# Transformer layers with retention, paged attention and pooling for prompt and samples

A Trainium2 kernel in Tile, and a series of changes to it. Each change is traced through the code, then its result is given.

The kernel runs `depth` layers over 512 prompt tokens, held as four tiles in `mix`, and 32 sample tokens. Each layer normalises its tokens, projects them with weights split into a high and a low part, applies retention, windowed pooling and attention over paged keys and values, and projects the gated mix back onto the residual. The work is written as Python generators, and `_Plan.run` picks the next step by earliest start and priority, so that the code emits PE, ACT, DVE and POOL instructions in the order planned and `manual_schedule` keeps it. Credits in `RES` stand for the slots of each counted tag, with two for the one `att` slot of two banks: a step takes them before it names a tile, and `X.put` gives them back. Semaphore waits come from tracked accesses to the tiles, and a slot passes to the next tile of its tag only after all accesses to the earlier one.

## The inputs

The reference program's inputs, by name, type and shape:

~~~text
x_prompt: float32 [1, 512, 1024]
x_sample: float32 [8, 4, 1024]
cache_k: float32 [2, 160, 128, 6, 64]
cache_v: float32 [2, 160, 128, 6, 64]
state_ret: float32 [2, 8, 6, 64, 64]
state_pool: float32 [2, 8, 15, 256]
page_table: int32 [8, 16]
norm_w: float32 [2, 1024]
w_in: float32 [2, 1024, 3584]
w_out: float32 [2, 1024, 1024]
ret_gn_w: float32 [2, 384]
q_norm_w: float32 [2, 64]
k_norm_w: float32 [2, 64]
pool_w: float32 [2, 4, 64, 64]
pool_b: float32 [2, 4, 64]
pool_scale: float32 [2, 256]
~~~

## The kernel

This version passes the check below. Parts that the changes do not touch are left out, as marked.

~~~python
import math
from contextlib import ExitStack
import numpy as np
import concourse.bass as bass
import concourse.tile as tile
from concourse import mybir
from concourse._compat import with_exitstack
F32 = mybir.dt.float32
F32R = mybir.dt.float32r
I32 = mybir.dt.int32
AF = mybir.ActivationFunctionType
OP = mybir.AluOpType
AX = mybir.AxisListType.X
PSUM = bass.MemoryType.PSUM
D = 1024
SEQ = 512
NS = 32
NTOK = SEQ + NS
NB = 8
NQ = 4
H = 6
HD = 64
PAST = 2048
PAGES = 16
PAGE = 128
BLOCKS = 8
EPS = 1e-6
BIG = 1e30
PBUF = 15
UW = PBUF + SEQ + NB * (PBUF + NQ)
U0S = PBUF + SEQ
WINDOWS = (2, 4, 8, 16)
COLS = {"rq": (0, 384), "rk": (384, 384), "rv": (768, 384), "rg": (1152, 384),
        "mq": (1536, 384), "mk": (1920, 384), "mv": (2304, 384), "mg": (2688, 384),
        "pu": (3072, 256), "pg": (3328, 256)}
WIDE = ["mq", "mk", "mv", "mg", "rq", "rk", "rv", "rg", "o0", "o1"]
NARROW = ["pu", "pg", "o2"]
TOKENS = ["mq", "mv", "mk", "rq", "rv", "rk", "o0", "o1", "o2"]
OUTC = {"o0": (0, 384), "o1": (384, 384), "o2": (768, 256)}
CST = {}
# ... lines 41 to 85 left out
_CONST = _constants()
RES = {"acc": 2, "tr": 2, "att": 2, "dec": 1, "pv": 1, "qk": 3, "t1": 2, "t2": 1, "dP": 1,
       "dPT": 1, "P": 2, "PT": 2, "whl": 5, "wraw": 4, "pk": 4, "pv_": 4, "qT": 1, "kT": 1, "kl": 1, "tv": 1, "pt": 1,
       "tabs": 1, "s2": 1, "ks": 1, "kTs": 1, "oPT": 1, "On": 1, "vst": 1, "kst": 1}
SHAPES = {"qk": 384, "t1": 384, "t2": 384, "dP": 256, "dPT": 256, "P": 512, "PT": 512,
          "wraw": 768, "pk": 768, "pv_": 768, "qT": 3072, "kT": 3072, "kl": 1536, "tv": 1536, "pt": 1536, "tabs": 768,
          "s2": UW, "ks": 384, "kTs": 96, "oPT": 128, "On": 512, "vst": 384, "kst": 384}
SP_PRIO = 2
class _Plan:
    HOP = 0.12
    def __init__(self):
        self.free = {e: 0.0 for e in ("PE", "ACT", "DVE", "POOL", "SP")}
        self.dma_free = 0.0
        self.done = {}
        self.res = {k: [0.0] * n for k, n in RES.items()}
        self.tasks = []
        self.seq = 0
        self.now = 0.0
        self.engine = None
        self.stage = 0
        self.dur = 0.0
        self.late = []
    def spawn(self, gen, prio=5, at=None):
        self.seq += 1
        t = {"gen": gen, "prio": (prio, self.seq), "ready": self.now if at is None else at}
        t["want"] = next(gen)
        self.tasks.append(t)
    def use(self, engine, us):
        assert engine == self.engine, (engine, self.engine)
        self.dur += us
    def flag(self, *key, at=None):
        self.late.append(("flag", key, at))
    def put(self, name, n=1, at=None):
        self.late.append(("put", name, n, at))
    def dma(self, kb, issue=0.6):
        self.dur += issue
        self.dma_free = max(self.dma_free, self.now + issue) + kb / 350.0
        return self.dma_free + 1.9
# ... lines 124 to 145 left out
    def run(self):
        while self.tasks:
            best = None
            for t in self.tasks:
                s = self._start(t)
                if s is not None and (best is None or (s[0], t["prio"]) < best[0]):
                    best = ((s[0], t["prio"]), s[1], t)
            assert best is not None, [(t["prio"], t["want"]) for t in self.tasks]
            (self.now, _), self.engine, t = best
            for name in t["want"][2]:
                r = self.res[name]
                r.remove(min(r))
            self.dur, self.late = 0.0, []
            self.stage += 1
            try:
                t["want"] = next(t["gen"])
            except StopIteration:
                self.tasks.remove(t)
            end = self.now + self.dur
            self.free[self.engine] = max(self.free[self.engine], end)
            t["ready"] = end + self.HOP
            for what, *x in self.late:
                if what == "flag":
                    self.done[x[0]] = end + self.HOP if x[1] is None else x[1]
                else:
                    self.res[x[0]] += [end + self.HOP if x[2] is None else x[2]] * x[1]
def R(engines, keys=(), get=()):
    return engines, tuple(keys), tuple(get)
class _Timed:
    def __init__(self, plan, name, eng):
        self.plan, self.name, self.eng, self.last = plan, name, eng, None
    @staticmethod
    def _span(x):
        lo = x.offset % x.ap[0][0]
        return x.tensor.name, lo, lo + sum(st * (n - 1) for st, n in x.ap[1:])
# ... lines 181 to 210 left out
def trunk(ctx, tc, depth, xp, xs, kv, sret, spool, pt, nrow, lpar, w384, w256, cst, y0,
          o_yp, o_ys, o_kp, o_vp, o_ks, o_vs, o_rp, o_rs, o_pp, o_ps):
    nc = tc.nc
    S = nc.sync
    X = _Plan()
    V, A, G = _Timed(X, "DVE", nc.vector), _Timed(X, "ACT", nc.scalar), _Timed(X, "POOL", nc.gpsimd)
    const = ctx.enter_context(tc.tile_pool(name="const", bufs=1))
    work = ctx.enter_context(tc.tile_pool(name="work", bufs=1))
    psum = ctx.enter_context(tc.tile_pool(name="psum", bufs=1, space=PSUM))
    E = mybir.EngineType
    ctx.enter_context(tc.manual_schedule(engines={E.PE, E.Activation, E.DVE, E.Pool}))
    def sb(shape, name, bufs, tag=None, dt=F32):
        return work.tile(shape, dt, name=name, tag=tag or name, bufs=bufs)
    def buf(tag):
        if tag == "whl":
            return sb([128, 2, 768], tag, RES[tag], dt=F32R)
        if tag == "kl":
            return sb([128, SHAPES[tag]], tag, RES[tag], dt=F32R)
        if tag in ("vst", "kst", "oPT"):
            return sb([96, SHAPES[tag]], tag, RES[tag], dt=F32R)
        return sb([128, SHAPES[tag]], tag, RES[tag])
    def ps(tag):
        if tag == "att":
            return psum.tile([128, 2, 512], F32, name=tag, tag=tag, bufs=1)
        return psum.tile([128, 512], F32, name=tag, tag=tag, bufs=RES[tag])
    def mm(out, lhsT, rhs, start=True, stop=True):
        nc.tensor.matmul(out, lhsT, rhs, start=start, stop=stop)
        columns = max(rhs.free_size(), lhsT.free_size()) * (4 if lhsT.dtype == F32 else 1)
        beside = out.offset >= out.ap[0][0]
        X.use("PE", 0.03 if beside else 0.002 + columns * 0.000417)
    def tr(out, in_, n):
        nc.tensor.transpose(out, in_, ident[:n, :n])
        X.use("PE", 0.107 if n > 32 else 0.06)
    def copy(out, in_):
        {"ACT": A.copy, "DVE": V.tensor_copy, "POOL": G.tensor_copy}[X.engine](out, in_)
    def add2(out, in0, in1, op):
        {"POOL": G, "DVE": V}[X.engine].tensor_tensor(out=out, in0=in0, in1=in1, op=op)
# ... lines 248 to 255 left out
    mix = const.tile([128, 8, SEQ], F32, name="mix")
    mixs = const.tile([128, 8, NS], F32, name="mixs")
    def ytile(t, c0=0, W=D):
        return mix[:, c0 // 128:(c0 + W) // 128, t * 128:(t + 1) * 128]
    def col3(x):
        return x.rearrange("p (k c) -> p k c", c=128)
    def heads(x):
        return x.rearrange("p (h e) -> p h e", h=H)
    ctile = const.tile([128, _CONST.shape[1]], F32, name="cst")
    ptt = const.tile([1, NB * PAGES], I32, name="ptt")
    def C(name):
        a, b = CST[name]
        return ctile[:, a:b]
# ... lines 269 to 273 left out
    hm = C("hmask")
    hmb = hm[:, :, None].to_broadcast([128, H, HD])
    XT = const.tile([128, 8, 2, NTOK], F32R, name="XT")
    X32 = const.tile([128, 8, NS], F32, name="X32")
    mhalf = const.tile([128, 8], F32, name="mhalf")
    qblk = const.tile([128, 3, NB, 32], F32, name="qblk")
    Sst = [const.tile([128, 3, 128], F32, name=f"Sst{i}") for i in range(2)]
    def rsq(out, x, n, rows, scale, eps=EPS):
        G.tensor_scalar(out, x, scale, eps, op0=OP.mult, op1=OP.add)
        G.tensor_tensor(out=out, in0=out, in1=mhalf[:rows, :n], op=OP.pow)
    order = ["mq", "mv", "mk", "pu", "pg", "mg", "rq", "rv", "rk", "rg", "o0", "o1", "o2"]
    chunks = [(l, n) for l in range(depth) for n in order]
    wt, raws, readers = {}, {}, {}
    def width(n):
        return 384 if n in WIDE else 256
    def slices(n):
        return (3, 2, 1, 0) if n[0] == "o" else (0, 1, 2, 3)
    def raw_tag(ci, s_):
        return "pk" if ci == 0 and s_ > 1 else "wraw"
    def read_raw(ci, s_):
        readers[ci, s_] -= 1
        if not readers[ci, s_]:
            X.put(raw_tag(ci, s_))
    def load_weights():
        for ci, (l, n) in enumerate(chunks):
            W = width(n)
            src = w384[l, WIDE.index(n)] if n in WIDE else w256[l, NARROW.index(n)]
            for s_ in slices(n):
                tag = raw_tag(ci, s_)
                yield R("SP", (), [tag])
                raw = raws[ci, s_] = buf(tag)
                S.dma_start(raw[:, :2 * W], src[s_])
                readers[ci, s_] = 2 if n in TOKENS else 1
                X.flag("raw", ci, s_, at=X.dma(W))
                X.flag("issued", ci, s_)
    def split_weights():
        for ci, (l, n) in enumerate(chunks):
            W2 = 2 * width(n)
            for s_ in slices(n):
                yield R("ACT", [("raw", ci, s_)], ["whl"])
                hl = wt[ci, s_] = buf("whl")
                A.copy(hl[:, 0, :W2], raws[ci, s_][:, :W2])
                def low(hl=hl, W2=W2, ci=ci, s_=s_):
                    yield R("DVE|POOL")
                    add2(hl[:, 1, :W2], raws[ci, s_][:, :W2], hl[:, 0, :W2].bitcast(F32), OP.subtract)
                    read_raw(ci, s_)
                    X.flag("w", ci, s_)
                X.spawn(low(), 4, X.now + X.dur + X.HOP)
    PASSES = ((0, 0), (1, 0), (0, 1))
    KS_IN = list(range(8))
    KS_OUT = [6, 7, 4, 5, 2, 3, 0, 1]
    def tok_piece(ci, n, t, a, ks, i):
        W = width(n)
        k = ks[i]
        w0, w1 = (wt[ci, k // 2][:, lo, (k % 2) * W:(k % 2 + 1) * W] for lo in range(2))
        for j, (xl, wl) in enumerate(PASSES):
            mm(a[:, :W], XT[:, k, xl, t * 128:(t + 1) * 128], w1 if wl else w0,
               start=i == 0 and j == 0, stop=i == 7 and j == 2)
    def feat_piece(ci, n, f, half, a, ks, i):
        W = width(n)
# ... lines 334 to 339 left out
    def chunk(ci, outs, ks=KS_IN):
        for oi_, (piece, keys, post) in enumerate(outs):
            for i in range(0, 8, 2):
                s_ = ks[i] // 2
                yield R("PE", [("w", ci, s_)] + ([] if i else list(keys)), [] if i else ["acc"])
                if i == 0:
                    a = ps("acc")
                piece(a, ks, i)
                piece(a, ks, i + 1)
                if oi_ == len(outs) - 1:
                    X.put("whl")
            X.spawn(post(a), 1, X.now + X.dur + X.HOP)
    def sample_piece(ci, n, x, keys, post):
        half = width(n) // 2
        order_ = slices(n)
        yield R("PE", [("raw", ci, s_) for s_ in order_] + list(keys), ["dec"])
        a = ps("dec")
        for s_ in order_:
            for d in range(2):
                for m in range(2):
                    p0 = 64 * d + NS * m
                    mm(a[p0:p0 + NS, :half], x[:, 2 * s_ + d, :], raws[ci, s_][:, (2 * d + m) * half:][:, :half],
                       start=s_ == order_[0], stop=s_ == order_[3])
            read_raw(ci, s_)
        X.spawn(post(a), 1, X.now + X.dur + X.HOP)
    kvt = {}
    def load_pages(part):
        tag = ("pk", "pv_")[part]
        for l in range(depth):
            for g in range(2):
                for n in range(BLOCKS):
                    for j in range(4):
                        yield R("SP", [("ptt",)], [tag])
                        if j == 0:
                            c = (g * BLOCKS + n) * 8
                            _, pages = nc.values_load_multi_w_load_instructions(
                                ptt[0:1, c:c + 8], engines=[mybir.EngineType.SP], min_val=0, max_val=159,
                                skip_runtime_bounds_check_because="page numbers lie in the pool")
                            X.dur += 0.29
                        t_ = kvt[l, g, n, j, part] = buf(tag).rearrange("p (h f) -> p h f", h=2)
                        for half in range(2):
                            S.dma_start(t_[:, half],
                                        kv[l][bass.ds(pages[2 * j + half], 1), :, part * 384:(part + 1) * 384]
                                        .rearrange("o p f -> (o p) f"))
                            X.flag("kv", l, g, n, j, part, half, at=X.dma(196, 0.56))
    def rmsnorm(l, t, L):
        rows = 128 if t < 4 else NS
        tag = ("qT", "kT", "tv", "tv", "PT")[t]
        st = sb([128, 3], "rst", 4)
        if t == 4:
            yield R("SP", [("ys", l)], ["P", "P"])
            x = [buf("P")[:rows] for _ in range(2)]
            for half in range(2):
                S.dma_start(x[half], (xs if l == 0 else y0[SEQ:, :])[:, half * 512:half * 512 + 512])
                X.flag("xs", l, at=X.dma(64))
            x = [col3(h) for h in x]
            yield R("ACT", [("xs", l)], [tag, tag])
            xn = [buf(tag)[:rows] for _ in range(2)]
            for half in range(2):
                A.activation(col3(xn[half]), x[half], AF.Square, accum_out=st[:rows, half:half + 1])
            yield R("POOL")
            G.tensor_tensor(out=st[:rows, 0:1], in0=st[:rows, 0:1], in1=st[:rows, 1:2], op=OP.add)
        else:
            x = ytile(t)
            yield R("ACT", [("y", l, t)], [tag])
            xn = buf(tag)[:, :D]
            A.activation(col3(xn), x, AF.Square, accum_out=st[:, 0:1])
            x, xn = ([v[:, 0:4], v[:, 4:8]] for v in (x, col3(xn)))
            xn = [v.rearrange("p k c -> p (k c)") for v in xn]
            yield R("POOL")
        rsq(st[:rows, 2:3], st[:rows, 0:1], 1, rows, 1.0 / D)
        c0 = t * 128
        left = [2]
        def turned(half):
            yield R("PE", [("cst0",)], ["tr"])
            p = ps("tr")
            for i in range(4):
                tr(p[:, i * rows:(i + 1) * rows], xn[half][:, i * 128:(i + 1) * 128], rows)
            left[0] -= 1
            if t == 4 or not left[0]:
                X.put(tag)
            pv = p[:, :4 * rows].rearrange("p (k n) -> p k n", k=4)
            ksl = slice(half * 4, half * 4 + 4)
            yield R("ACT")
            A.copy(XT[:, ksl, 0, c0:c0 + rows], pv)
            if t == 4:
                A.copy(X32[:, ksl, :], pv)
            yield R("DVE")
            V.tensor_tensor(out=XT[:, ksl, 1, c0:c0 + rows], in0=pv,
                            in1=XT[:, ksl, 0, c0:c0 + rows].bitcast(F32), op=OP.subtract)
            X.put("tr")
            X.flag("x", l, t, half)
        row = col3(L["rowp"][:rows, :D])
        for half in range(2):
            if half == 0 or t == 0:
                yield R("DVE", [("rowp", l)])
            V.scalar_tensor_tensor(col3(xn[half]), x[half], st[:rows, 2:3], row[:, half * 4:half * 4 + 4],
                                   op0=OP.mult, op1=OP.mult)
            if t == 4:
                X.put("P")
            X.spawn(turned(half), 0, X.now + X.dur + X.HOP)
        if t == 4:
            X.flag("normed", l)
    def join_sample(a, out, W):
        half = W // 2
        yield R("ACT", (), ["t2"])
        t_ = buf("t2")
        A.copy(t_[:64, :half], a[64:128, :half])
        yield R("DVE")
        for m in range(2):
# ... lines 450 to 453 left out
    def projected(a, dst, t, Ct, St, scale=None):
# ... lines 455 to 460 left out
        if scale is None:
# ... lines 462 to 465 left out
            else:
                yield R("ACT")
                sq = dst
                A.activation(d3, s3, AF.Square)
        yield R("DVE", (), ["t1", "t2"])
        t1, t2 = heads(buf("t1")[:rows]), heads(buf("t2")[:rows])
        V.tensor_tensor(out=t1, in0=s3, in1=Ct[:rows][:, None, :].to_broadcast([rows, H, HD]), op=OP.mult)
        sa = St[:rows, 0:32][:, None, :].to_broadcast([rows, H, 32])
        sb_ = St[:rows, 32:64][:, None, :].to_broadcast([rows, H, 32])
        V.tensor_tensor(out=t2[:, :, 0:32], in0=s3[:, :, 32:64], in1=sa, op=OP.mult)
        V.tensor_tensor(out=t2[:, :, 32:64], in0=s3[:, :, 0:32], in1=sb_, op=OP.mult)
        if t < 4:
            X.put("acc")
        if scale is None:
            st = sb([128, 2, 8], "qst", 2)
            V.tensor_reduce(out=st[:rows, 0, :H], in_=heads(sq[:rows]), axis=AX, op=OP.add)
            if t == 4:
                X.put("t1")
            yield R("POOL")
            rsq(st[:rows, 1, :H], st[:rows, 0, :H], H, rows, 1.0 / HD)
            scale = st[:rows, 1, :H]
            yield R("DVE")
            V.tensor_tensor(out=t1, in0=t1, in1=t2, op=OP.add)
        else:
            yield R("DVE|POOL")
            add2(t1, t1, t2, OP.add)
            yield R("DVE")
        V.tensor_tensor(out=d3, in0=t1, in1=scale[:, :, None].to_broadcast([rows, H, HD]), op=OP.mult)
        X.put("t1")
        X.put("t2")
# ... lines 496 to 558 left out
    def head_pick(pv_, out):
# ... lines 560 to 562 left out
        X.put("pv")
    def to_mix(o_, mul, keys=()):
        yield R("PE", keys, ["tr"])
        p = ps("tr")
# ... lines 567 to 571 left out
    def group_norm(on, n):
# ... lines 573 to 579 left out
        def scaled(by, op):
            o3 = on[:, :n * HD].rearrange("p (h e) -> p h e", h=n)
            V.tensor_tensor(out=o3, in0=o3, in1=by.to_broadcast([128, n, HD]), op=op)
# ... lines 583 to 589 left out
        def deviation():
            yield R("POOL")
            rsq(st[:, 1, :n, 0], st[:, 0, :n, 1], n, 128, 1.0)
            X.flag(*key)
        X.spawn(deviation(), 1, X.now + X.dur + X.HOP)
        yield R("DVE")
        scaled(st[:, 0, :n, 0:1], OP.subtract)
        yield R("DVE", [key])
        scaled(st[:, 1, :n, 0:1], OP.mult)
    def layer(l):
        ci = l * len(order)
        L = {}
        def parameters():
            yield R("SP", (), ["pt"])
            rowp = L["rowp"] = buf("pt")
            S.dma_start(rowp[:, :D], nrow[l:l + 1, :D].to_broadcast([128, D]))
            X.flag("rowp", l, at=X.dma(512))
            X.flag("rowp issued", l)
            yield R("SP", [("cst1 issued",)])
            S.dma_start(rowp[:, D:D + 256], nrow[l:l + 1, D:].to_broadcast([128, 256]))
            X.flag("rowq", l, at=X.dma(128))
            yield from tables(0)
            yield from tables(1)
            yield R("DVE", [("normed", l)])
            X.put("pt")
        def scales():
            yield R("SP", [("rowq", l)])
            par = L["par"] = sb([128, 7 + 256], "par", 1)
            S.dma_start(par, lpar[l])
            X.flag("par", l, at=X.dma(132))
            yield R("DVE", [("par", l)])
            gnw = L["gnw"] = sb([128, 3], "gnw", 1)
            V.tensor_scalar(gnw, par[:, 0:3], 0.5, None, op0=OP.mult)
            psc = L["psc"] = sb([128, 4], "psc", 1)
            V.tensor_scalar(psc[:, 0:2], par[:, 5:7], 0.5, None, op0=OP.mult)
            V.tensor_tensor(out=psc[:, 2:4], in0=psc[:, 0:2], in1=par[:, 3:5], op=OP.mult)
            X.flag("consts", l)
        def tables(i):
            yield R("DVE", [("rowp", l), ("rowq", l), ("cst1",)], ["tabs"])
            tabs = L["tabs", i] = buf("tabs")[:, :10 * HD].rearrange("p (j t e) -> p j t e", j=2, t=5)
            for j, base in enumerate((cos, sin)):
                c0 = D + 128 * i + 64 * j
                V.scalar_tensor_tensor(tabs[:, j], base, (0.125, 1.0)[i],
                                       L["rowp"][:, c0:c0 + 64][:, None, :].to_broadcast([128, 5, HD]),
                                       op0=OP.mult, op1=OP.mult)
            X.flag("tabs", l, i)
        def row_max(src, g, col):
            V.tensor_reduce(out=L["stat"][g][:, 0, col:col + 1], in_=src, axis=AX, op=OP.max, negate=True)
        def row_exp(P, src, g, col):
            st = L["stat"][g]
            A.activation(P, src, AF.Exp, bias=st[:, 0, col:col + 1], accum_out=st[:, 1, col:col + 1])
        def unit(g, n):
            keys = [[("kv", l, g, n, j, part, half) for j in range(4) for half in range(2)] for part in range(2)]
# ... lines 643 to 652 left out
            P, PT = buf("dP"), buf("dPT")
# ... lines 654 to 678 left out
        def own_unit(g):
# ... lines 680 to 693 left out
            P = buf("dP")[:, :NS]
# ... lines 695 to 700 left out
            PT = buf("oPT")
# ... lines 702 to 709 left out
        def own_units():
            for g in range(2):
                yield from own_unit(g)
            X.put("vst")
        def combine(g):
# ... lines 715 to 737 left out
            yield R("DVE")
            V.tensor_tensor(out=c_[:, 3, :], in0=c_[:, 2, :], in1=st[:, 1, :], op=OP.mult)
            V.tensor_reduce(out=c_[:, 4, 1:2], in_=c_[:, 3, :], axis=AX, op=OP.add)
            V.reciprocal(c_[:, 4, 2:3], c_[:, 4, 1:2])
            V.tensor_scalar(c_[:, 2, :], c_[:, 2, :], c_[:, 4, 2:3], 0.5, op0=OP.mult, op1=OP.mult)
            V.tensor_tensor(out=On, in0=On, in1=c_[:, 2, 0:8, None].to_broadcast([128, 8, HD]), op=OP.mult)
            o_ = sb([128, HD], "row", 2)
            V.tensor_reduce(out=o_, in_=On.rearrange("p n e -> p e n"), axis=AX, op=OP.add)
            X.flag("comb", l, g)
            V.scalar_tensor_tensor(o_, L["own"][g], c_[:, 2, 8:9], o_, op0=OP.mult, op1=OP.add)
            def mul(p, hs):
                m_ = mixs[hs, 3:6, 16 * g:16 * g + 16].rearrange("p k (j q) -> p k j q", j=4)
                V.tensor_tensor(out=m_, in0=p, in1=m_, op=OP.mult)
            yield from to_mix(o_, mul, [("mg", l, f, 1) for f in range(3)])
            X.flag("dec", l, g)
        def post_mq(t):
            def f(a):
                yield R("DVE", [("tabs", l, 0)], ["qk"])
                q_ = buf("qk")
                yield from projected(a, q_, t, L["tabs", 0][:, 0, t], L["tabs", 0][:, 1, t])
                L["roped", 0] = L.get(("roped", 0), 0) + 1
                if L["roped", 0] == 5:
# ... lines 760 to 775 left out
        def stack(vs):
# ... lines 777 to 779 left out
            X.flag("vst", l)
        def post_mv(t):
            def f(a):
                if t == 0:
# ... lines 784 to 828 left out
        def attention(qi, i):
# ... lines 830 to 844 left out
            def head(h2):
                yield R("ACT", (), ["P"])
                P = buf("P")[:, :n]
# ... lines 848 to 888 left out
        def useg(f):
            return L["U"][:, f, U0S:].rearrange("p (b n) -> p b n", b=NB)
        def start_pool():
            yield R("SP", (), ["t2", "pt"])
            hist = buf("t2")[:, :2 * NB * PBUF].rearrange("p (f n) -> p f n", f=2)
            U = L["U"] = buf("pt")[:, :2 * UW].rearrange("p (f n) -> p f n", f=2)
            S.dma_start(hist, spool[l].rearrange("f p n -> p f n"))
            X.flag("hist", l, at=X.dma(120))
            yield R("DVE", [("hist", l)])
            V.memset(U[:, :, 0:PBUF], 0.0)
            for f in range(2):
                V.tensor_copy(useg(f)[:, :, 0:PBUF], hist[:, f].rearrange("p (b n) -> p b n", b=NB))
            X.put("t2")
            X.flag("U", l)
        def post_pu(f, half):
            def g(a):
                n0 = 256 * half
                yield R("ACT|DVE", [("U", l)])
                copy(L["U"][:, f, PBUF + n0:PBUF + n0 + 256], a[:, :256])
                if half:
                    copy(useg(f)[:, :, PBUF:], a[:, 256:256 + NS].rearrange("p (b q) -> p b q", b=NB))
                X.put("acc")
                if half:
                    X.spawn(pool(f), 2, X.now + X.dur + X.HOP)
                    if f == 1:
                        X.spawn(pool_state(), 3, X.now + X.dur + X.HOP)
            return g
# ... lines 916 to 1057 left out
        def ret_state(c, k_):
# ... lines 1059 to 1061 left out
            for h in range(H):
                i, h2 = divmod(h, 2)
                mm(u_[64 * h2:64 * h2 + 64, i * 64:(i + 1) * 64], k_[:, h * 64:(h + 1) * 64],
                   L["rtv"][:, c, h * 64:(h + 1) * 64])
            X.put("qk")
            u3 = u_[:, :192].rearrange("p (i e) -> p i e", i=3)
            if c == 0:
                yield R("ACT")
            elif c < 3:
                yield R("DVE")
            else:
                yield R("DVE", (), ["t2"])
                rout = buf("t2")[:, :192].rearrange("p (i e) -> p i e", i=3)
            for h2 in range(2):
                hs = slice(64 * h2, 64 * h2 + 64)
                if c == 0:
                    A.copy(Sst[0][hs, :, hs], u3[hs])
                else:
                    out = Sst[c % 2][hs, :, hs] if c < 3 else rout[hs]
                    V.tensor_tensor(out=out, in0=Sst[(c - 1) % 2][hs, :, hs], in1=u3[hs], op=OP.add)
            X.put("pv")
            X.flag("S", l, c)
            if c == 3:
                V.tensor_tensor(out=rout, in0=rout, in1=C("gend")[:, :, None].to_broadcast([128, 3, HD]), op=OP.mult)
                yield R("SP")
                S.dma_start(o_rp[l].rearrange("(i p) e -> p i e", i=3), rout)
                X.put("t2", at=X.dma(98))
        def ret_chunk(c):
            cs = slice(c * 128, (c + 1) * 128)
            rqT, rkT, rtv = L["rqT"], L["rkT"], L["rtv"]
            yield R("PE", [("rqT", l, c)], ["att", "att"])
            a = ps("att")
            for i in range(3):
                for h2 in range(2):
                    hs = slice(64 * h2, 64 * h2 + 64)
                    mm(a[:, h2, i * 128:(i + 1) * 128], rkT[hs, i, cs], rqT[hs, i, cs])
            yield R("DVE", (), ["P", "P"])
            am = [buf("P") for _ in range(2)]
            for h2 in range(2):
                V.tensor_tensor(out=am[h2][:, :384].rearrange("p (a n) -> p a n", a=3),
                                in0=a[:, h2, :384].rearrange("p (a n) -> p a n", a=3),
                                in1=C("retmask")[:, None, :].to_broadcast([128, 3, 128]), op=OP.mult)
            X.put("att", 2)
            yield R("PE", [("S", l, c - 1)] if c else [("rtv", l, 0)], ["pv"])
            o_ = ps("pv")
            for i in range(3):
                if c:
                    mm(o_[:, i * 128:(i + 1) * 128], rqT[:, i, cs], Sst[(c - 1) % 2][:, i, :], start=True, stop=False)
                for h2 in range(2):
                    h = 2 * i + h2
                    mm(o_[:, h * 64:(h + 1) * 64], am[h2][:, i * 128:(i + 1) * 128],
                       rtv[:, c, h * 64:(h + 1) * 64], start=c == 0, stop=c == 0 or h2 == 1)
            X.flag("rout", l, c)
            X.put("P", 2)
            yield R("ACT", (), ["PT"])
            on = buf("PT")
            A.copy(on[:, :384], o_[:, :384])
            X.put("pv")
            yield from group_norm(on, H)
            yield R("PE", (), ["tr"])
            p = ps("tr")
            for i in range(3):
                tr(p[:, i * 128:(i + 1) * 128], on[:, i * 128:(i + 1) * 128], 128)
            X.put("PT")
            yield R("DVE")
            V.tensor_tensor(out=mix[:, 0:3, cs], in0=p[:, :384].rearrange("p (i n) -> p i n", i=3),
# ... lines 1128 to 1131 left out
            if L["rets"] == 4:
                for tag in ("qT", "kT", "tv"):
                    X.put(tag)
        def ret_sample():
            rqblk = L["rqblk"]
            for g in range(2):
                yield R("PE", [("rqs", l)], ["dec"])
                a = ps("dec")
                for i in range(3):
                    for j in range(4):
                        mm(a[32 * j:32 * j + 32, :NS], rqblk[:, i, 4 * g + j, :], L["rkTs"][:, i, :],
                           start=i == 0, stop=i == 2)
                yield R("DVE")
                am = sb([128, NS], "so", 1)
                V.tensor_tensor(out=am, in0=a[:, :NS], in1=C("ownmul")[:, g * NS:(g + 1) * NS], op=OP.mult)
                X.put("dec")
                yield R("PE", (), ["tr"])
                p = ps("tr")
                tr(p[:NS, :128], am, 128)
                yield R("ACT", (), ["oPT"])
                at = buf("oPT")
                yield from stacked(p[:NS, :128], at, 2)
                X.put("tr")
                yield R("PE", [("S0", l)], ["dec"])
                S0 = L["S0"]
                x_ = ps("dec")
                for i in range(3):
                    for j in range(4):
                        mm(x_[32 * j:32 * j + 32, :HD], rqblk[:, i, 4 * g + j, :], S0[:, i, 4 * g + j, :],
                           start=i == 0, stop=i == 2)
                if g:
                    X.put("tabs")
                    X.put("kTs")
                yield R("ACT")
                xc = sb([128, HD], "row", 2)
                A.copy(xc, x_[:, :HD])
                X.put("dec")
                yield R("PE", [("rvs", l)], ["pv"])
                o_ = ps("pv")
                mm(o_[:, :384], at, L["rvst"])
                X.put("oPT")
                on = sb([128, HD], "row", 2)
                yield from head_pick(o_[:, :384], lambda: on)
                V.tensor_tensor(out=on, in0=on, in1=xc, op=OP.add)
                yield from group_norm(on, 1)
                def mul(p, hs):
                    V.tensor_tensor(out=mixs[hs, 0:3, 16 * g:16 * g + 16].rearrange("p k (j q) -> p k j q", j=4),
                                    in0=p, in1=L["gnw"][hs, :, None, None].to_broadcast([64, 3, 4, 4]), op=OP.mult)
                yield from to_mix(on, mul)
            X.flag("rets", l)
# ... lines 1182 to 1231 left out
        def post_out(name, t):
            c0, W = OUTC[name]
            rows = 128 if t < 4 else NS
            got = [("res", l, name, t)]
            def f(a):
                if t < 4:
                    yield R("DVE", got)
                    res = L["res", name, t]
                    out = ytile(t, c0, W)
                    V.tensor_tensor(out=out, in0=col3(a[:, :W]), in1=col3(res[:, :W]), op=OP.add)
                    X.put("acc")
                else:
                    yield R("DVE", (), ["t1"])
                    z_ = buf("t1")[:NS, :W]
                    yield from join_sample(a, z_, W)
                    yield R("DVE", got)
                    res = L["res", name, t]
                    V.tensor_tensor(out=z_, in0=z_, in1=res[:NS, :W], op=OP.add)
                X.put("qk")
                if t == 4:
                    yield R("SP")
                    S.dma_start(o_ys[:, c0:c0 + W] if l == depth - 1 else y0[SEQ:, c0:c0 + W], z_)
                    at = X.dma(48)
                    X.put("t1", at=at)
                    if name == "o2":
                        X.flag("ys", l + 1, at=at)
                elif l == depth - 1:
                    send(col3(o_yp[t * 128:t * 128 + 128, c0:c0 + W]), out, W / 2)
                elif name == "o2":
                    X.flag("y", l + 1, t)
                    send(col3(y0[t * 128:t * 128 + rows, :]), ytile(t), 512)
            return f
        def dense():
            c = lambda n: ci + order.index(n)
            feat = lambda n, f, h: (lambda a, ks, i: feat_piece(c(n), n, f, h, a, ks, i))
            halves = [(f, h) for f in range(3) for h in range(2)]
            def tokens(n, post, keys=lambda t: [], ks=KS_IN):
                piece = lambda t: (lambda a, ks, i: tok_piece(c(n), n, t, a, ks, i))
                return chunk(c(n), [(piece(t), keys(t), post(t)) for t in range(4)], ks)
            seen4 = [("x", l, 4, 0), ("x", l, 4, 1)]
            mixed = [("dec", l, g) for g in range(2)] + [(n, l, f, 1) for n, m in (("pg", 2), ("rg", 3)) for f in range(m)]
            for n, post, x, keys in (("mq", post_mq, X32, seen4), ("mv", post_mv, X32, seen4),
                                     ("mk", post_mk, X32, seen4), ("rq", post_rq, X32, [("pool", l, 1)]),
                                     ("rv", post_rv, X32, []), ("rk", post_rk, X32, []),
                                     ("o0", lambda t: post_out("o0", t), mixs, mixed),
                                     ("o1", lambda t: post_out("o1", t), mixs, mixed),
                                     ("o2", lambda t: post_out("o2", t), mixs, mixed)):
                X.spawn(sample_piece(c(n), n, x, keys, post(4)), SP_PRIO)
            yield from tokens("mq", post_mq, lambda t: [("x", l, t, 0), ("x", l, t, 1)])
            yield from tokens("mv", post_mv)
            yield from tokens("mk", post_mk)
            X.spawn(start_pool(), 2)
            yield from chunk(c("pu"), [(feat("pu", f, h), [], post_pu(f, h)) for f, h in halves[:4]])
            yield from chunk(c("pg"), [(feat("pg", f, h), [], post_gate(6 + f, h, False, [("pool", l, f)],
                                                                        ("pg", l, f, h))) for f, h in halves[:4]])
            seen = lambda f, h: [("mixm", l, qi, f) for qi in (2 * h, 2 * h + 1)]
            yield from chunk(c("mg"), [(feat("mg", f, h), [], post_gate(3 + f, h, True, seen(f, h), ("mg", l, f, h)))
                                       for h in range(2) for f in range(3)])
            yield from tokens("rq", post_rq)
            yield from tokens("rv", post_rv)
            yield from tokens("rk", post_rk)
            for t in range(4):
                X.spawn(split_mix(t), 3)
            ret_of = lambda h: [("retc", l, t) for t in (2 * h, 2 * h + 1)] + ([("rets", l)] if h else [])
            def rg():
                for x in chunk(c("rg"), [(feat("rg", f, h), [], post_gate(f, h, False, ret_of(h), ("rg", l, f, h)))
                                         for h in range(2) for f in range(3)]):
                    yield x
                    if not hasattr(rg, "n"):
                        rg.n = 0
                    rg.n += 1
                    if rg.n == 12:
                        X.flag("rgmm", l, 0)
                    if rg.n == 24:
                        X.flag("rgmm", l, 1)
            X.spawn(residual(), 2)
            yield from rg()
            if l + 1 < depth:
                layers[l + 1]["begin"]()
            for n in ("o0", "o1", "o2"):
                yield from tokens(n, lambda t: post_out(n, t), lambda t: [("mix", l, t)], KS_OUT)
        def begin():
            X.spawn(parameters(), 2)
            X.spawn(scales(), 6)
            for t in range(5):
                X.spawn(rmsnorm(l, t, L), 0)
        return {"dense": dense, "begin": begin, "L": L}
    def start():
        yield R("SP")
        S.dma_start(ytile(0), col3(xp[0:128]))
        X.flag("y", 0, 0, at=X.dma(512))
        layers[0]["begin"]()
        i0, i1 = CST["ident"]
        yield R("SP", [("rowp issued", 0)])
        S.dma_start(ctile[:, i0:i1], cst[:, i0:i1])
        X.flag("cst0", at=X.dma(64))
        X.spawn(load_weights(), 3)
        X.spawn(split_weights(), 4)
        X.spawn(start2(), 2)
        X.spawn(load_pages(0), 5)
        X.spawn(load_pages(1), 5)
    def clear():
        yield R("POOL")
        G.memset(qblk, 0.0)
        X.flag("zeros")
        G.memset(mhalf, -0.5)
        for s_ in Sst:
            G.memset(s_, 0.0)
    def warm():
        yield R("PE", [("zeros",)], ["pv"])
        o_ = ps("pv")
        for _ in range(4):
            mm(o_[:, :384], qblk[:, 0, 0:4, :].rearrange("p b r -> p (b r)"),
               qblk[:, 0:2].rearrange("p i b r -> p (i b r)")[:, :384])
        X.put("pv")
    def start2():
        for t in range(1, 4):
            yield R("SP", [("issued", 0, 1 if t == 1 else 3)])
            S.dma_start(ytile(t), col3(xp[t * 128:(t + 1) * 128]))
            X.flag("y", 0, t, at=X.dma(512))
            if t == 2:
                X.flag("ys", 0)
                yield R("SP")
                i0, i1 = CST["ident"]
                S.dma_start(ctile[:, i1:], cst[:, i1:])
                X.flag("cst1", at=X.dma(_CONST.shape[1] / 2))
                X.flag("cst1 issued")
        yield R("SP")
        S.dma_start(ptt, pt)
        X.flag("ptt", at=X.dma(1))
    layers = [layer(l) for l in range(depth)]
    def dense():
        for l in range(depth):
            yield from layers[l]["dense"]()
    X.spawn(start(), 0)
    X.spawn(clear(), 0)
    X.spawn(warm(), 0)
    X.spawn(dense(), 9)
    X.run()
def _layout(inputs):
    g = lambda n: np.asarray(inputs[n])
    f32 = np.float32
    w_in, w_out = g("w_in"), g("w_out")
    L = w_in.shape[0]
    def chunk(name):
        if name in COLS:
            c, w = COLS[name]
            m = w_in[:, :, c:c + w]
        else:
            c, w = OUTC[name]
            m = w_out[:, :, c:c + w]
        return m.reshape(L, 4, 2, 128, w).transpose(0, 1, 3, 2, 4).reshape(L, 4, 128, 2 * w)
    ck, cv = g("cache_k"), g("cache_v")
    P = ck.shape[1]
    kv = np.empty((L, P, 128, 768), f32)
    kv[..., :384].reshape(L, P, 128, 3, 128)[...] = ck.reshape(L, P, PAGE, 3, 128).transpose(0, 1, 4, 3, 2)
    kv[..., 384:] = cv.reshape(L, P, PAGE, 384)
    qn, kn = g("q_norm_w"), g("k_norm_w")
    sw = lambda w: np.concatenate([w[:, 32:], w[:, :32]], 1)
    nrow = np.concatenate([g("norm_w"), qn, sw(qn), kn, sw(kn)], 1)
    lpar = np.zeros((L, 128, 7 + 256), f32)
    lpar[:, :, 0:3] = g("ret_gn_w").reshape(L, 3, 128).transpose(0, 2, 1)
    lpar[:, :, 3:5] = g("pool_b").reshape(L, 2, 128).transpose(0, 2, 1)
    lpar[:, :, 5:7] = g("pool_scale").reshape(L, 2, 128).transpose(0, 2, 1)
    pw = g("pool_w")
    for f in range(2):
        for s in range(2):
            lpar[:, 64 * s:64 * s + 64, 7 + f * 128 + 64 * s:7 + f * 128 + 64 * s + 64] = pw[:, 2 * f + s]
    sr = g("state_ret").reshape(L, NB, 3, 128, HD).transpose(0, 2, 3, 1, 4).reshape(L, 3, 128, NB * HD)
    sp = g("state_pool").reshape(L, NB, PBUF, 2, 128).transpose(0, 3, 4, 1, 2).reshape(L, 2, 128, NB * PBUF)
    out = {"xp": g("x_prompt").reshape(SEQ, D), "xs": g("x_sample").reshape(NS, D), "kv": kv, "sret": sr,
           "spool": sp, "pt": g("page_table").reshape(2, 4, BLOCKS, 2).transpose(0, 2, 1, 3).reshape(1, -1), "nrow": nrow, "lpar": lpar,
           "w384": np.stack([chunk(n) for n in WIDE], 1), "w256": np.stack([chunk(n) for n in NARROW], 1),
           "cst": _CONST}
    return {k: np.ascontiguousarray(v) for k, v in out.items()}
# ... lines 1407 to 1419 left out
def _program(nc, arrays, depth):
    a = {n: nc.dram_tensor(n, v.shape, mybir.dt.from_np(v.dtype), kind="ExternalInput").ap()
         for n, v in arrays.items()}
    y0 = nc.dram_tensor("y0", (NTOK, D), F32, kind="Internal").ap()
    o = {n: nc.dram_tensor("o_" + n, s, F32, kind="ExternalOutput").ap() for n, s in _out_shapes(depth).items()}
# ... lines 1425 to 1438 left out
~~~

## The check

Each version is built for the chip and then run in the instruction-level simulator with its race detector on. The run must end, and the outputs must be finite and agree with the reference within bounds. A version can fail by a data race (a PSUM bank conflict among them), a semaphore race, a deadlock, NaN or inf, wrong values, a read of memory that it has not written, or a refusal by the build. The simulator fills memory that was never written with NaN and refuses most reads of bytes that still belong to an earlier tile. Tile gives a tile its slot at its first write; tiles of one tag take their slots in the order in which the code first writes them, while other ready work may be reordered; a deadlock over slots is found when the kernel is built.

## Change 1, to the kernel above

This one passes the check and is taken as given; some later changes start from it.

~~~diff
--- before.py
+++ after.py
@@ -401,12 +401,20 @@
             G.tensor_tensor(out=st[:rows, 0:1], in0=st[:rows, 0:1], in1=st[:rows, 1:2], op=OP.add)
         else:
             x = ytile(t)
-            yield R("ACT", [("y", l, t)], [tag])
+            first = l == 0 and t == 0
+            yield R("ACT", [("y", 0, 0, 0) if first else ("y", l, t)], [tag])
             xn = buf(tag)[:, :D]
-            A.activation(col3(xn), x, AF.Square, accum_out=st[:, 0:1])
-            x, xn = ([v[:, 0:4], v[:, 4:8]] for v in (x, col3(xn)))
-            xn = [v.rearrange("p k c -> p (k c)") for v in xn]
-            yield R("POOL")
+            xn3 = col3(xn)
+            if first:
+                A.activation(xn3[:, 0:4], x[:, 0:4], AF.Square, accum_out=st[:, 0:1])
+                yield R("ACT", [("y", 0, 0, 1)])
+                A.activation(xn3[:, 4:8], x[:, 4:8], AF.Square, accum_out=st[:, 1:2])
+                yield R("POOL")
+                G.tensor_tensor(out=st[:, 0:1], in0=st[:, 0:1], in1=st[:, 1:2], op=OP.add)
+            else:
+                A.activation(xn3, x, AF.Square, accum_out=st[:, 0:1])
+                yield R("POOL")
+            x, xn = [x[:, 0:4], x[:, 4:8]], [xn[:, 0:512], xn[:, 512:D]]
         rsq(st[:rows, 2:3], st[:rows, 0:1], 1, rows, 1.0 / D)
         c0 = t * 128
         left = [2]
@@ -429,11 +437,10 @@
                             in1=XT[:, ksl, 0, c0:c0 + rows].bitcast(F32), op=OP.subtract)
             X.put("tr")
             X.flag("x", l, t, half)
-        row = col3(L["rowp"][:rows, :D])
         for half in range(2):
             if half == 0 or t == 0:
-                yield R("DVE", [("rowp", l)])
-            V.scalar_tensor_tensor(col3(xn[half]), x[half], st[:rows, 2:3], row[:, half * 4:half * 4 + 4],
+                yield R("DVE", [("row", l, half)] + ([("row", l, 1)] if t else []))
+            V.scalar_tensor_tensor(col3(xn[half]), x[half], st[:rows, 2:3], col3(L["row"][half][:rows]),
                                    op0=OP.mult, op1=OP.mult)
             if t == 4:
                 X.put("P")
@@ -600,10 +607,19 @@
         ci = l * len(order)
         L = {}
         def parameters():
-            yield R("SP", (), ["pt"])
+            yield R("SP" if l else "ACT", (), ["pt"])
             rowp = L["rowp"] = buf("pt")
-            S.dma_start(rowp[:, :D], nrow[l:l + 1, :D].to_broadcast([128, D]))
-            X.flag("rowp", l, at=X.dma(512))
+            if l:
+                L["row"] = [rowp[:, :512], rowp[:, 512:D]]
+                S.dma_start(rowp[:, :D], nrow[l:l + 1, :D].to_broadcast([128, D]))
+                at = X.dma(512)
+                for i in range(2):
+                    X.flag("row", l, i, at=at)
+            else:
+                nc.scalar.dma_start(rowp[0:1, :D], nrow[l:l + 1, :D])
+                X.use("ACT", 0.06)
+                X.flag("row1", at=X.now + 2.2)
+                X.spawn(spread_row(), 0)
             X.flag("rowp issued", l)
             yield R("SP", [("cst1 issued",)])
             S.dma_start(rowp[:, D:D + 256], nrow[l:l + 1, D:].to_broadcast([128, 256]))
@@ -612,6 +628,20 @@
             yield from tables(1)
             yield R("DVE", [("normed", l)])
             X.put("pt")
+        def spread_row():
+            yield R("POOL")
+            ones = L["rowp"][0:1, D + 256:D + 384]
+            G.memset(ones, 1.0)
+            L["row"] = []
+            for i, tag in enumerate(("pv", "dec")):
+                yield R("PE", [("row1",)], [tag])
+                a = ps(tag)
+                mm(a, ones, L["rowp"][0:1, i * 512:(i + 1) * 512])
+                L["row"].append(a)
+                X.flag("row", l, i)
+            yield R("DVE", [("normed", l)])
+            X.put("pv")
+            X.put("dec")
         def scales():
             yield R("SP", [("rowq", l)])
             par = L["par"] = sb([128, 7 + 256], "par", 1)
@@ -625,7 +655,7 @@
             V.tensor_tensor(out=psc[:, 2:4], in0=psc[:, 0:2], in1=par[:, 3:5], op=OP.mult)
             X.flag("consts", l)
         def tables(i):
-            yield R("DVE", [("rowp", l), ("rowq", l), ("cst1",)], ["tabs"])
+            yield R("DVE", [("rowq", l), ("cst1",)], ["tabs"])
             tabs = L["tabs", i] = buf("tabs")[:, :10 * HD].rearrange("p (j t e) -> p j t e", j=2, t=5)
             for j, base in enumerate((cos, sin)):
                 c0 = D + 128 * i + 64 * j
@@ -1317,10 +1347,11 @@
                 X.spawn(rmsnorm(l, t, L), 0)
         return {"dense": dense, "begin": begin, "L": L}
     def start():
+        layers[0]["begin"]()
         yield R("SP")
-        S.dma_start(ytile(0), col3(xp[0:128]))
-        X.flag("y", 0, 0, at=X.dma(512))
-        layers[0]["begin"]()
+        for i in range(2):
+            S.dma_start(ytile(0, 512 * i, 512), col3(xp[0:128, 512 * i:512 * i + 512]))
+            X.flag("y", 0, 0, i, at=X.dma(256))
         i0, i1 = CST["ident"]
         yield R("SP", [("rowp issued", 0)])
         S.dma_start(ctile[:, i0:i1], cst[:, i0:i1])
@@ -1337,13 +1368,6 @@
         G.memset(mhalf, -0.5)
         for s_ in Sst:
             G.memset(s_, 0.0)
-    def warm():
-        yield R("PE", [("zeros",)], ["pv"])
-        o_ = ps("pv")
-        for _ in range(4):
-            mm(o_[:, :384], qblk[:, 0, 0:4, :].rearrange("p b r -> p (b r)"),
-               qblk[:, 0:2].rearrange("p i b r -> p (i b r)")[:, :384])
-        X.put("pv")
     def start2():
         for t in range(1, 4):
             yield R("SP", [("issued", 0, 1 if t == 1 else 3)])
@@ -1365,7 +1389,6 @@
             yield from layers[l]["dense"]()
     X.spawn(start(), 0)
     X.spawn(clear(), 0)
-    X.spawn(warm(), 0)
     X.spawn(dense(), 9)
     X.run()
 def _layout(inputs):
~~~

## Change 2, on top of change 1

~~~diff
--- before.py
+++ after.py
@@ -314,7 +314,7 @@
                 hl = wt[ci, s_] = buf("whl")
                 A.copy(hl[:, 0, :W2], raws[ci, s_][:, :W2])
                 def low(hl=hl, W2=W2, ci=ci, s_=s_):
-                    yield R("DVE|POOL")
+                    yield R("POOL" if ci == 0 and s_ < 2 else "DVE|POOL")
                     add2(hl[:, 1, :W2], raws[ci, s_][:, :W2], hl[:, 0, :W2].bitcast(F32), OP.subtract)
                     read_raw(ci, s_)
                     X.flag("w", ci, s_)
@@ -607,7 +607,7 @@
         ci = l * len(order)
         L = {}
         def parameters():
-            yield R("SP" if l else "ACT", (), ["pt"])
+            yield R("SP", (), ["pt"])
             rowp = L["rowp"] = buf("pt")
             if l:
                 L["row"] = [rowp[:, :512], rowp[:, 512:D]]
@@ -616,9 +616,8 @@
                 for i in range(2):
                     X.flag("row", l, i, at=at)
             else:
-                nc.scalar.dma_start(rowp[0:1, :D], nrow[l:l + 1, :D])
-                X.use("ACT", 0.06)
-                X.flag("row1", at=X.now + 2.2)
+                S.dma_start(rowp[0:1, :D], nrow[l:l + 1, :D])
+                X.flag("row1", at=X.dma(4))
                 X.spawn(spread_row(), 0)
             X.flag("rowp issued", l)
             yield R("SP", [("cst1 issued",)])
@@ -1348,10 +1347,13 @@
         return {"dense": dense, "begin": begin, "L": L}
     def start():
         layers[0]["begin"]()
-        yield R("SP")
-        for i in range(2):
-            S.dma_start(ytile(0, 512 * i, 512), col3(xp[0:128, 512 * i:512 * i + 512]))
-            X.flag("y", 0, 0, i, at=X.dma(256))
+        yield R("ACT")
+        nc.scalar.dma_start(ytile(0, 0, 512), col3(xp[0:128, 0:512]))
+        X.use("ACT", 0.06)
+        X.flag("y", 0, 0, 0, at=X.now + 3.2)
+        yield R("SP", [("rowp issued", 0)])
+        S.dma_start(ytile(0, 512, 512), col3(xp[0:128, 512:1024]))
+        X.flag("y", 0, 0, 1, at=X.dma(256))
         i0, i1 = CST["ident"]
         yield R("SP", [("rowp issued", 0)])
         S.dma_start(ctile[:, i0:i1], cst[:, i0:i1])
@@ -1368,6 +1370,13 @@
         G.memset(mhalf, -0.5)
         for s_ in Sst:
             G.memset(s_, 0.0)
+    def warm():
+        yield R("PE", [("zeros",)], ["pv"])
+        o_ = ps("pv")
+        for _ in range(4):
+            mm(o_[:, :384], qblk[:, 0, 0:4, :].rearrange("p b r -> p (b r)"),
+               qblk[:, 0:2].rearrange("p i b r -> p (i b r)")[:, :384])
+        X.put("pv")
     def start2():
         for t in range(1, 4):
             yield R("SP", [("issued", 0, 1 if t == 1 else 3)])
~~~

The change moves the layer 0 norm row to the SP queue and the first half of `ytile(0)` to the ACT queue, pins two early `low` steps to POOL, and restores `warm`. Two things are to be checked: whether `warm` and `spread_row` can share the single `pv` slot in the order written, and whether each `AF.Square` over `ytile(0)` waits for its own half's DMA.

The spawns at the foot of `trunk` are `start()`, `clear()` and `dense()`. The version it starts from has no `X.spawn(warm(), 0)`, and this diff adds only the definition. `warm` is a generator function that nothing calls, so it takes no credit and issues no matmul. `spread_row` shares `pv` with no warm-up tile.

`nc.scalar.dma_start` fills `ytile(0, 0, 512)`, blocks 0 to 3, and raises `("y", 0, 0, 0)`. `S.dma_start` fills blocks 4 to 7 and raises `("y", 0, 0, 1)`. The first `AF.Square` reads `x[:, 0:4]` behind the first flag, the second `x[:, 4:8]` behind the second. Each is thus emitted after the DMA whose bytes it reads, and the tracked overlap gives it that DMA's completion wait. The first load is issued on ACT ahead of the waiting instruction, and the second is issued on SP, so ACT cannot block either load.

The pinned `low` steps run `add2` through `G` on `whl` and raw weight tiles, all in SBUF, which POOL can reach.

Verdict: it passes the check.

Result: the version passed the check.

## Change 3, to the kernel above

~~~diff
--- before.py
+++ after.py
@@ -277,7 +277,7 @@
     X32 = const.tile([128, 8, NS], F32, name="X32")
     mhalf = const.tile([128, 8], F32, name="mhalf")
     qblk = const.tile([128, 3, NB, 32], F32, name="qblk")
-    Sst = [const.tile([128, 3, 128], F32, name=f"Sst{i}") for i in range(2)]
+    Sst = [const.tile([128, 3, HD], F32, name=f"Sst{i}") for i in range(2)]
     def rsq(out, x, n, rows, scale, eps=EPS):
         G.tensor_scalar(out, x, scale, eps, op0=OP.mult, op1=OP.add)
         G.tensor_tensor(out=out, in0=out, in1=mhalf[:rows, :n], op=OP.pow)
@@ -477,7 +477,7 @@
         if t < 4:
             X.put("acc")
         if scale is None:
-            st = sb([128, 2, 8], "qst", 2)
+            st = sb([128, 2, 8], "qst", 4)
             V.tensor_reduce(out=st[:rows, 0, :H], in_=heads(sq[:rows]), axis=AX, op=OP.add)
             if t == 4:
                 X.put("t1")
@@ -741,7 +741,7 @@
             V.reciprocal(c_[:, 4, 2:3], c_[:, 4, 1:2])
             V.tensor_scalar(c_[:, 2, :], c_[:, 2, :], c_[:, 4, 2:3], 0.5, op0=OP.mult, op1=OP.mult)
             V.tensor_tensor(out=On, in0=On, in1=c_[:, 2, 0:8, None].to_broadcast([128, 8, HD]), op=OP.mult)
-            o_ = sb([128, HD], "row", 2)
+            o_ = sb([128, HD], "do", 1)
             V.tensor_reduce(out=o_, in_=On.rearrange("p n e -> p e n"), axis=AX, op=OP.add)
             X.flag("comb", l, g)
             V.scalar_tensor_tensor(o_, L["own"][g], c_[:, 2, 8:9], o_, op0=OP.mult, op1=OP.add)
@@ -1075,10 +1075,10 @@
             for h2 in range(2):
                 hs = slice(64 * h2, 64 * h2 + 64)
                 if c == 0:
-                    A.copy(Sst[0][hs, :, hs], u3[hs])
+                    A.copy(Sst[0][hs], u3[hs])
                 else:
-                    out = Sst[c % 2][hs, :, hs] if c < 3 else rout[hs]
-                    V.tensor_tensor(out=out, in0=Sst[(c - 1) % 2][hs, :, hs], in1=u3[hs], op=OP.add)
+                    out = Sst[c % 2][hs] if c < 3 else rout[hs]
+                    V.tensor_tensor(out=out, in0=Sst[(c - 1) % 2][hs], in1=u3[hs], op=OP.add)
             X.put("pv")
             X.flag("S", l, c)
             if c == 3:
@@ -1105,12 +1105,13 @@
             yield R("PE", [("S", l, c - 1)] if c else [("rtv", l, 0)], ["pv"])
             o_ = ps("pv")
             for i in range(3):
-                if c:
-                    mm(o_[:, i * 128:(i + 1) * 128], rqT[:, i, cs], Sst[(c - 1) % 2][:, i, :], start=True, stop=False)
                 for h2 in range(2):
                     h = 2 * i + h2
+                    hs = slice(64 * h2, 64 * h2 + 64)
+                    if c:
+                        mm(o_[:, h * 64:(h + 1) * 64], rqT[hs, i, cs], Sst[(c - 1) % 2][hs, i], stop=False)
                     mm(o_[:, h * 64:(h + 1) * 64], am[h2][:, i * 128:(i + 1) * 128],
-                       rtv[:, c, h * 64:(h + 1) * 64], start=c == 0, stop=c == 0 or h2 == 1)
+                       rtv[:, c, h * 64:(h + 1) * 64], start=c == 0)
             X.flag("rout", l, c)
             X.put("P", 2)
             yield R("ACT", (), ["PT"])
@@ -1142,7 +1143,7 @@
                         mm(a[32 * j:32 * j + 32, :NS], rqblk[:, i, 4 * g + j, :], L["rkTs"][:, i, :],
                            start=i == 0, stop=i == 2)
                 yield R("DVE")
-                am = sb([128, NS], "so", 1)
+                am = sb([128, NS], "sam", 1)
                 V.tensor_tensor(out=am, in0=a[:, :NS], in1=C("ownmul")[:, g * NS:(g + 1) * NS], op=OP.mult)
                 X.put("dec")
                 yield R("PE", (), ["tr"])
@@ -1163,7 +1164,7 @@
                     X.put("tabs")
                     X.put("kTs")
                 yield R("ACT")
-                xc = sb([128, HD], "row", 2)
+                xc = sb([128, HD], "sxc", 1)
                 A.copy(xc, x_[:, :HD])
                 X.put("dec")
                 yield R("PE", [("rvs", l)], ["pv"])
~~~

The change stores `Sst` without its off-diagonal blocks, applies it by per-head matmuls over 64 partitions, and gives several small tiles new tags or slot counts. Two things are to be checked: whether `to_mix` can read the `o_` of `combine(0)` without waiting on work behind the next write to the one-slot `do`, and whether each head's matmul pair accumulates correctly in the shared `pv` bank.

`to_mix` uses the `o_` of `combine(0)` from a PE step behind the `("mg", l, f, 1)` flags. The next write to `do` is in `combine(1)`, behind group 1's pages: 8 × 4 × 2 × 2 = 128 loads at `X.dma(196, 0.56)`, about 72 us at 350 KB per us. The `mg` chunk takes nothing from those pages, so the read does not wait for that write.

Each state matmul has `start` True, and its partner adds with `start=c == 0`, False here. A later head's start clears bits across the whole bank, but every earlier head's columns are finished, so the flags are right. The operands `rqT[hs, i, cs]` and `Sst[(c - 1) % 2][hs, i]`, however, lie on partitions 0 to 63 for `h2` 0 and 64 to 127 for `h2` 1: two row tiles. Both write all 128 partitions of the one bank of `o_`, 64 columns each, with only a PE matmul and no wait between. The Trainium skill, "PSUM — Partial Sum Buffer", leaves ordering such pairs to software. The `att` scores use the same halves but write `a[:, h2]`, two banks. At `c` = 1 the `pv` writes race.

Verdict: it fails with a data race.

Result: the version failed with a data race.

~~~text
PsumBankConflict: PSUM bank conflict (core 0): PE WRITE(pv_4044) and the earlier PE WRITE(pv_4044) both use PSUM bank 0, partitions 0-31, and nothing orders them: the earlier instruction is PE instruction #1704 and engine PE is only synchronized with PE instructions through #1690. PSUM collision: two Tensor Engine matmuls from different row tiles (stationary operands at SBUF partitions 0 and 64, tiling mode 64x128) write the same PSUM bank quadrant (partitions 0-127 and 0-127) without ordering. The PE array runs different row tiles of one tiling mode concurrently; on trn2 this is NRT error 1004 (PSUM_COLLISION) at 4 or more fp32 columns per matmul and silently wrong sums at 1-2 columns. Order the two with a semaphore wait, or put them on different banks. (neuron-cc's scheduler fences such pairs, in a pass concourse does not run; Tile serializes the accesses to each PSUM bank.)
[cut]
~~~

## Change 4, on top of change 1

~~~diff
--- before.py
+++ after.py
@@ -91,6 +91,7 @@
           "wraw": 768, "pk": 768, "pv_": 768, "qT": 3072, "kT": 3072, "kl": 1536, "tv": 1536, "pt": 1536, "tabs": 768,
           "s2": UW, "ks": 384, "kTs": 96, "oPT": 128, "On": 512, "vst": 384, "kst": 384}
 SP_PRIO = 2
+WARM = 1
 class _Plan:
     HOP = 0.12
     def __init__(self):
@@ -439,8 +440,9 @@
             X.flag("x", l, t, half)
         for half in range(2):
             if half == 0 or t == 0:
-                yield R("DVE", [("row", l, half)] + ([("row", l, 1)] if t else []))
-            V.scalar_tensor_tensor(col3(xn[half]), x[half], st[:rows, 2:3], col3(L["row"][half][:rows]),
+                yield R("DVE", [("row", l)])
+                row = col3(L["row"][:rows])
+            V.scalar_tensor_tensor(col3(xn[half]), x[half], st[:rows, 2:3], row[:, half * 4:half * 4 + 4],
                                    op0=OP.mult, op1=OP.mult)
             if t == 4:
                 X.put("P")
@@ -610,11 +612,9 @@
             yield R("SP" if l else "ACT", (), ["pt"])
             rowp = L["rowp"] = buf("pt")
             if l:
-                L["row"] = [rowp[:, :512], rowp[:, 512:D]]
+                L["row"] = rowp[:, :D]
                 S.dma_start(rowp[:, :D], nrow[l:l + 1, :D].to_broadcast([128, D]))
-                at = X.dma(512)
-                for i in range(2):
-                    X.flag("row", l, i, at=at)
+                X.flag("row", l, at=X.dma(512))
             else:
                 nc.scalar.dma_start(rowp[0:1, :D], nrow[l:l + 1, :D])
                 X.use("ACT", 0.06)
@@ -632,16 +632,14 @@
             yield R("POOL")
             ones = L["rowp"][0:1, D + 256:D + 384]
             G.memset(ones, 1.0)
-            L["row"] = []
-            for i, tag in enumerate(("pv", "dec")):
-                yield R("PE", [("row1",)], [tag])
-                a = ps(tag)
-                mm(a, ones, L["rowp"][0:1, i * 512:(i + 1) * 512])
-                L["row"].append(a)
-                X.flag("row", l, i)
+            yield R("PE", [("row1",)], ["att", "att"])
+            a = ps("att")
+            for i in range(2):
+                mm(a[:, i], ones, L["rowp"][0:1, i * 512:(i + 1) * 512])
+            L["row"] = a.rearrange("p i n -> p (i n)")
+            X.flag("row", l)
             yield R("DVE", [("normed", l)])
-            X.put("pv")
-            X.put("dec")
+            X.put("att", 2)
         def scales():
             yield R("SP", [("rowq", l)])
             par = L["par"] = sb([128, 7 + 256], "par", 1)
@@ -1368,6 +1366,13 @@
         G.memset(mhalf, -0.5)
         for s_ in Sst:
             G.memset(s_, 0.0)
+    def warm():
+        yield R("PE", [("zeros",)], ["pv"])
+        o_ = ps("pv")
+        for _ in range(WARM):
+            mm(o_[:, :384], qblk[:, 0, 0:4, :].rearrange("p b r -> p (b r)"),
+               qblk[:, 0:2].rearrange("p i b r -> p (i b r)")[:, :384])
+        X.put("pv")
     def start2():
         for t in range(1, 4):
             yield R("SP", [("issued", 0, 1 if t == 1 else 3)])
@@ -1389,6 +1394,7 @@
             yield from layers[l]["dense"]()
     X.spawn(start(), 0)
     X.spawn(clear(), 0)
+    X.spawn(warm(), 0)
     X.spawn(dense(), 9)
     X.run()
 def _layout(inputs):
~~~

The change puts layer 0's spread norm row into both banks of one `att` tile, under a single `row` flag, and adds a `warm` task with one matmul into `pv`. Two things are to be checked: whether `att` stays held until the last `rmsnorm` read of `L["row"]`, and whether the rearranged view of `a` gives each half of the row the bank its matmul wrote.

`RES["att"]` is 2 and `spread_row` takes both credits, returning them with `X.put("att", 2)` behind `("normed", l)`. `rmsnorm(0, 4)` raises that flag, but reads by tiles 0 to 3 are accesses to the same tile, and its slot passes on only after all of them. A later user such as `ret_chunk` needs `("rqT", l, c)`, from a projection that `dense` starts after the four `mq` pieces; these wait for `("x", l, t, 0)` and `("x", l, t, 1)`, raised after tile `t` has read the row. `warm` uses `pv`: one credit taken, one returned, and one matmul as the tile's only access.

The `att` tile is `[128, 2, 512]` fp32, 2 KiB or one bank per index. Matmul `i` fills `a[:, i]` from columns 512·i of `rowp`. The view puts element (i, n) at column 512·i + n, and `row[:, half * 4:half * 4 + 4]` covers the 512 columns from 512·half, which is bank `half`. The single `row` flag is raised after both matmuls, so neither half is read before its write.

Verdict: it passes the check.

Result: the version passed the check.
